# A change to a kernel

A Trainium2 kernel in Tile for eight cores. Each change is traced through the code before it is run; then its result is given, and at the end why.

## The inputs

From the reference program:

~~~python
D_MODEL = 1024
BATCH = 1
SEQ = 1024
DEPTH = 1
D_CONV = D_MODEL // 2
CONV_WIDTH = 31
M_INNER = D_MODEL // 2
M_HEADS = 4
M_HEAD_DIM = M_INNER // M_HEADS
QK_CONV_WIDTH = 4
CHUNK = 64
N_GROUPS = 4
E_PER_GROUP = 8
N_EXPERTS = N_GROUPS * E_PER_GROUP
TOP_K = 2
D_EXPERT = D_MODEL // 2
EXPERT_ROWS = 128
RMS_EPS = 1e-6
LN_EPS = 1e-5
IN_WIDTHS = (D_CONV, D_CONV, M_INNER, M_INNER, M_INNER, M_INNER, M_HEADS, M_HEADS, D_MODEL, D_MODEL)
D_IN = 2 * D_CONV + 4 * M_INNER + 2 * M_HEADS + 2 * D_MODEL
kernel_name = "hybrid_conformer_mlstm_hmoe_adaln"
_drawn_inputs = setup_float32
def setup_float32(seed: int = 0) -> dict:
    key = jax.random.key(0)
    ks = jax.random.split(key, 32)
    L, D = DEPTH, D_MODEL
    def nrm(k, shape, scale):
        return jax.random.normal(k, shape, jnp.float32) * scale
    b_if = jnp.concatenate([
        nrm(ks[6], (L, M_HEADS), 0.1),
        jnp.linspace(3.0, 6.0, M_HEADS, dtype=jnp.float32)[None, :] + nrm(ks[7], (L, M_HEADS), 0.1)], axis=-1)
    return {
        "x": nrm(ks[0], (BATCH, SEQ, D), 1.0),
        "c": nrm(ks[1], (BATCH, D), 1.0),
        "w_ada": nrm(ks[2], (L, D, 6 * D), 0.5 * D ** -0.5),
        "b_ada": nrm(ks[3], (L, 6 * D), 0.02),
        "g_norm1": 1.0 + nrm(ks[4], (L, D), 0.02),
        "w_in": nrm(ks[5], (L, D, D_IN), D ** -0.5),
        "b_if": b_if,
        "conv_dw_w": nrm(ks[8], (L, CONV_WIDTH, D_CONV), CONV_WIDTH ** -0.5),
        "conv_dw_b": nrm(ks[9], (L, D_CONV), 0.02),
        "conv_ln_g": 1.0 + nrm(ks[10], (L, D_CONV), 0.02),
        "conv_ln_b": nrm(ks[11], (L, D_CONV), 0.02),
        "w_conv_out": nrm(ks[12], (L, D_CONV, D), D_CONV ** -0.5),
        "qk_conv_w": nrm(ks[13], (L, QK_CONV_WIDTH, 2 * M_INNER), QK_CONV_WIDTH ** -0.5),
        "qk_conv_b": nrm(ks[14], (L, 2 * M_INNER), 0.02),
        "m_norm_g": 1.0 + nrm(ks[15], (L, M_INNER), 0.02),
        "w_m_out": nrm(ks[16], (L, M_INNER, D), M_INNER ** -0.5),
        "w_out": nrm(ks[17], (L, D, D), D ** -0.5),
        "g_norm2": 1.0 + nrm(ks[18], (L, D), 0.02),
        "w_rg": nrm(ks[19], (L, D, N_GROUPS), D ** -0.5),
        "b_rg": nrm(ks[20], (L, N_GROUPS), 0.01),
        "w_re": nrm(ks[21], (L, D, N_EXPERTS), D ** -0.5),
        "b_re": nrm(ks[22], (L, N_EXPERTS), 0.01),
        "w_e_gate": nrm(ks[23], (L, N_EXPERTS, D, D_EXPERT), D ** -0.5),
        "w_e_up": nrm(ks[24], (L, N_EXPERTS, D, D_EXPERT), D ** -0.5),
        "w_e_down": nrm(ks[25], (L, N_EXPERTS, D_EXPERT, D), D_EXPERT ** -0.5),
        "g_final": 1.0 + nrm(ks[26], (D,), 0.02),
    }
def setup_float32(seed=0):
    import zlib
    import numpy as np
    out = dict(_drawn_inputs(seed))
    spreads = {}
    factors = {'b_ada': 2.913,
     'g_norm1': 8.0,
     'conv_dw_b': 8.0,
     'conv_ln_g': 8.0,
     'conv_ln_b': 8.0,
     'qk_conv_b': 8.0,
     'm_norm_g': 8.0,
     'g_norm2': 5.55,
     'b_rg': 8.0,
     'b_re': 8.0,
     'g_final': 2.8}
    for name, (base, spread) in spreads.items():
        noise = np.random.default_rng([zlib.crc32(name.encode()), seed]).standard_normal(out[name].shape)
        drawn = base * np.exp(spread * noise) if base else spread * noise
        out[name] = __import__('jax').numpy.asarray(drawn.astype(out[name].dtype))
    for name, factor in factors.items():
        out[name] = (out[name] * factor).astype(out[name].dtype)
    return out
def setup_inputs():
    return {k: jnp.asarray(v).astype(jnp.bfloat16) for k, v in setup_float32(0).items()}
~~~

## The kernel

This version passes the check below. Parts that the changes do not touch are left out, as marked.

~~~python
import numpy as np
import concourse.bass as bass
from concourse import mybir
RG = [list(range(8))]
NEG = -1.0e30
def input_shard_spec():
    return {}
def _const_table():
    t = np.zeros((128, 384), np.float32)
    p = np.arange(128)
    t[:, 0:128] = np.eye(128)
    t[:, 128:256] = (p[:, None] <= p[None, :])
# ... lines 13 to 31 left out
def kernel(tc, ins, outs):
    nc = tc.nc
    bf, f32, f16, fr = (mybir.dt.bfloat16, mybir.dt.float32, mybir.dt.float16, mybir.dt.float32r)
    i32, u32 = mybir.dt.int32, mybir.dt.uint32
    AF, OP, AX = mybir.ActivationFunctionType, mybir.AluOpType, mybir.AxisListType
    V, S, G, T = nc.vector, nc.scalar, nc.gpsimd, nc.tensor
    ds = bass.ds
# ... lines 39 to 41 left out
    head = (pid >> 1).with_bounds(min_val=0, max_val=3)
    x, w_in = ins["x"], ins["w_in"]
    def bcast(ap, n):
        return ap.unsqueeze(len(ap.shape)).to_broadcast(list(ap.shape) + [n])
# ... lines 46 to 50 left out
    with (
        tc.sbuf_pool(name="keep", bufs=1) as K,
        tc.psum_pool(name="ps", bufs=8) as PS,
        tc.tile_pool(name="dr", bufs=1, space=bass.MemoryType.DRAM) as DR,
    ):
        def ps(shape, dt, name):
            return PS.tile(shape, dt, name=name, tag="b")
        F_ = tc.sbuf_pool(name="pf", bufs=1, side="right")
        PF = F_.__enter__()
        A = tc.sbuf_pool(name="pa", bufs=1)
        PA = A.__enter__()
        X_ = tc.sbuf_pool(name="px", bufs=1)
        PX = X_.__enter__()
        pidg = nc.gpsimd.partition_id()
        headg = (pidg >> 1).with_bounds(min_val=0, max_val=3)
# ... lines 66 to 68 left out
        def ld(dst, src, eng=None):
            return (eng or nc.sync).dma_start(out=dst, in_=src)
# ... lines 71 to 79 left out
        def ldw(o, n, c0, eng):
            return ld(wr[:, :, o:o + n], w_in[0][:, ds(c0, n)].rearrange("(k p) c -> p k c", p=128), eng)
# ... lines 82 to 90 left out
        for j in range(8):
            xt = PX.tile([128, 1024], bf, name="xt", bufs=7)
            xld.append(ld(xt[:], x[0][128 * j:128 * j + 128, :], nc.sync))
            xts.append(xt)
# ... lines 95 to 118 left out
        ld(bif8[:], ins["b_if"][0:1, :].to_broadcast([128, 8]))
        brt = PA.tile([128, 36], bf, name="brt")
        ld(brt[:, 0:4], ins["b_rg"][0:1, :].to_broadcast([128, 4]))
        ld(brt[:, 4:36], ins["b_re"][0:1, :].to_broadcast([128, 32]))
# ... lines 123 to 127 left out
        wts = []
        def load_expert(pool, e, offs=None):
            out, dmas = [], []
            for q, (nm, key, kt, n) in enumerate((("wg", "w_e_gate", 8, 512), ("wu", "w_e_up", 8, 512), ("wd", "w_e_down", 4, 1024))):
                kw = {} if offs is None else {"offset": offs + 8192 * q}
                t = pool.tile([128, kt, n], bf, name=f"{nm}{e}", **kw)
                src = ins[key][0][ds(pid + 8 * e, 1)].rearrange("o (k p) f -> p (o k) f", p=128)
                for h in range(2):
                    sl = slice(h * kt // 2, (h + 1) * kt // 2)
                    dmas.append(ld(t[:, sl, :], src[:, sl, :]))
                out.append(t)
            wts.append(out)
# ... lines 140 to 147 left out
        ybufs = [DR.tile([1024, 512], bf, name=f"ybuf{h}") for h in range(2)]
        zt = PA.tile([128, 64], bf, name="zt")
        V.memset(zt[:], 0.0)
        for yb in ybufs:
            ld(yb[:].rearrange("(p a) (b f) -> p (a b) f", p=128, f=64), zt[:].unsqueeze(1).to_broadcast([128, 64, 64]))
        idf, tri, stri = ct[:, 0:128], ct[:, 128:256], ct[:, 256:384]
        idb = K.tile([128, 128], bf, name="idb")
        V.tensor_copy(idb[:], idf)
        nhf = K.tile([128, 8], f32, name="nhf")
        V.memset(nhf[:], -0.5)
        def rsq(out, ms, n=1):
            G.tensor_tensor(out, ms, nhf[:, 0:n], op=OP.pow)
        cols = K.tile([128, 128], f32, name="cols")
        prc = ps([128, 8], bf, "prc")
        T.transpose(prc[:], rowsA[0:8, :], idb[0:8, 0:8])
# ... lines 163 to 173 left out
            pm = ps([128, n, 2], f32, "pm" + name)
# ... lines 175 to 187 left out
        T.transpose(pr[:], rowsA[:], idb[0:64, 0:64])
# ... lines 189 to 192 left out
        xT = PX.tile([128, 8, 1024], fr, name="xT")
        def x_tile(j):
            S.activation(junk[:], xts[j][:], AF.Square, accum_out=ss[:, j:j + 1])
            px = ps([128, 8, 128], bf, "px")
            for k in range(8):
                T.transpose(px[:, k, :], xts[j][:, 128 * k:128 * k + 128], idb[:])
            V.tensor_copy(xT[:, :, 128 * j:128 * j + 128], px[:])
        def rstd_half(h):
            c = slice(4 * h, 4 * h + 4)
            i = G.tensor_scalar(rstd[:, c], ss[:, c], 1.0 / 1024, 1e-6, op0=OP.mult, op1=OP.add)
# ... lines 203 to 205 left out
        def rbc_half(h):
            p1 = ps([128, 512], f32, "p1")
            for j4 in range(4):
                j = 4 * h + j4
                T.matmul(p1[:, 128 * j4:128 * j4 + 128], rstd[:, j:j + 1].to_broadcast([128, 128]), idf, start=True, stop=True)
            S.copy(rbc[:, 512 * h:512 * h + 512], p1[:])
# ... lines 212 to 225 left out
        V.tensor_tensor(ifm[:], wr[:, :, 832:840].rearrange("p k (a b) -> p k a b", a=2),
                        pts[:, 4:12].rearrange("p (a b) -> p a b", a=2).unsqueeze(1).to_broadcast([128, 8, 2, 4]), op=OP.mult)
        ifs = PA.tile([128, 8, 2], f32, name="ifs")
        V.tensor_reduce(ifs[:], ifm[:], axis=AX.X, op=OP.add)
# ... lines 230 to 236 left out
        for k in range(8):
            l = sh16[:, k:k + 1].to_broadcast([128, 128])
            T.matmul(pt_[:, 0:448], l, wr[:, k, 384:832], start=k == 0, stop=k == 7)
        for k in range(8):
            l = sh16[:, k:k + 1].to_broadcast([128, 128])
            T.matmul(pt_[:, 448:450], l, ifb[:, k, :], start=k == 0, stop=k == 7)
        S.copy(sht[:, 0:450], pt_[:])
# ... lines 244 to 248 left out
        V.tensor_copy(vt[:, :, 128:130], cst[:].unsqueeze(1).to_broadcast([128, 8, 2]))
        gsend = PA.tile([128, 8, 320], f16, name="gsend")
        ift = PA.tile([128, 8, 4], f32, name="ift")
        def setup_columns():
            prb = ps([128, 64], bf, "prb")
            T.transpose(prb[:], rowsB[:], idb[0:64, 0:64])
# ... lines 255 to 265 left out
            V.tensor_reduce(qkb[:], cols[:, 78:86].rearrange("p (g w) -> p g w", g=2), axis=AX.X, op=OP.add)
# ... lines 267 to 270 left out
            V.tensor_copy(dw2[:].rearrange("p (d c) -> p d c", d=2), dww[0:32, :].unsqueeze(1).to_broadcast([32, 2, 64]))
            T.matmul(pw[:], dw2[:], idb[0:32, 0:32], start=True, stop=True)
# ... lines 273 to 279 left out
            G.tensor_tensor(D[0:64], idf[0:64, 0:64].unsqueeze(1).to_broadcast([64, 16, 64]), bcast(wp[0:64, :], 64), op=OP.mult)
            G.tensor_tensor(D[64:128], idf[64:128, 64:128].unsqueeze(1).to_broadcast([64, 16, 64]), bcast(wp[64:128, :], 64), op=OP.mult)
            dqs = []
            for g in range(2):
                dq = PA.tile([128, 4, 128], f16, name=f"dq{g}")
                G.tensor_tensor(dq[:], idf.unsqueeze(1).to_broadcast([128, 4, 128]), bcast(cols[:, 78 + 4 * g:82 + 4 * g], 128), op=OP.mult)
                dqs.append(dq)
# ... lines 287 to 290 left out
        for j in range(8):
# ... lines 292 to 303 left out
            for k in range(8):
                T.matmul(pz[:], xT[:, k, 128 * j:128 * j + 128], wt[:, k, :], start=k == 0, stop=k == 7)
            zj = PX.tile([128, 452], f32, name="zj", bufs=2)
            V.scalar_tensor_tensor(zj[:], pz[:], rstd[:, j:j + 1], sht[:], op0=OP.mult, op1=OP.add)
            S.activation(gsend[:, j, :], zj[:, 128:448], AF.Tanh, scale=0.5)
            S.copy(vt[:, j, 0:128], zj[:, 0:128])
            G.tensor_copy(ift[:, j, :], zj[:, 448:452])
# ... lines 311 to 313 left out
        for h in range(2):
            hs = slice(512 * h, 512 * h + 512)
            pz = ps([128, 512], f32, "pz")
            for k in range(8):
                T.matmul(pz[:], wc[:, k, 256:384], xT[:, k, hs], start=k == 0, stop=k == 7)
            tz = PX.tile([128, 512], f32, name="tz", bufs=2)
            V.tensor_tensor(tz[:], pz[:], rbc[:, hs], op=OP.mult)
            tb = PX.tile([64, 512], f32, name="tb", bufs=2)
# ... lines 322 to 324 left out
            S.copy(U[64:128, 33 + 512 * h:545 + 512 * h], U[0:64, 32 + 512 * h:544 + 512 * h])
        qk = []
        for g in range(2):
            raw = PA.tile([128, 1032], f16, name=f"raw{g}")
            V.tensor_copy(raw[:, 0:8], nsh[:, g:g + 1].to_broadcast([128, 8]))
            qk.append(raw)
        def qk_half(g, h):
            pz = ps([128, 512], f32, "pz")
            for k in range(8):
                T.matmul(pz[:], wc[:, k, 128 * g:128 * g + 128], xT[:, k, 512 * h:512 * h + 512], start=k == 0, stop=k == 7)
# ... lines 335 to 338 left out
        V.tensor_reduce(bia[:], bsel[:], axis=AX.X, op=OP.add)
# ... lines 340 to 374 left out
        S.copy(csend[:], pcv[:])
        ptm = ps([8, 8], f32, "ptm")
        T.matmul(ptm[:], cm[:, 127:128].to_broadcast([8, 8]), idf[0:8, 0:8], start=True, stop=True)
# ... lines 378 to 380 left out
        sl = PA.tile([8, 8], f32, name="sl")
        V.tensor_scalar(sl[:], tri[0:8, 0:8], -1.0, 1.0, op0=OP.mult, op1=OP.add)
        V.tensor_tensor(tms[:], ptm[:], sl[:], op=OP.mult)
        pmx = PA.tile([8, 1], f32, name="pmx")
        V.tensor_reduce(pmx[:], tms[:], axis=AX.X, op=OP.max)
# ... lines 386 to 395 left out
        S.copy(nmb[:], pnm[:])
# ... lines 397 to 404 left out
        for a in range(2):
            V.tensor_tensor(dgA[:, a, :].rearrange("p (i t) -> p i t", i=4), nmb[:].rearrange("p (i t) -> p i t", i=4),
                            pt[:, 12 + 128 * a:140 + 128 * a].unsqueeze(1).to_broadcast([128, 4, 128]), op=OP.add)
        grcv = K.tile([128, 8, 320], f16, name="grcv")
        exch(grcv[:], gsend[:], "R p S f -> S p R f", "rearrange")
# ... lines 410 to 420 left out
        W_ = tc.sbuf_pool(name="pw", bufs=1, side="right", reuse_waits="tile")
        PW = W_.__enter__()
        Y_ = tc.sbuf_pool(name="py", bufs=1, reuse_waits="tile")
        PY = Y_.__enter__()
        wco = PW.tile([128, 4, 1024], bf, name="wco", offset=0)
        ld(wco[:], ins["w_conv_out"][0].rearrange("(k p) c -> p k c", p=128))
# ... lines 427 to 430 left out
        for s in range(8):
# ... lines 432 to 437 left out
            Es.append(E)
        qT = PA.tile([128, 512], f16, name="qT")
        kT = PA.tile([128, 1024], f16, name="kT")
        for g in range(2):
            dq = dqs[g]
            for h in range(2):
# ... lines 444 to 446 left out
                if g == 1:
                    S.activation(kT[:, 512 * h:512 * h + 512], pq[:], AF.Silu, bias=qkb[:, 1:2])
                else:
                    qs = PY.tile([128, 2, 2, 128], f32, name="qs", bufs=2)
                    S.activation(qs[:].rearrange("p a b c -> p (a b c)"), pq[:], AF.Silu, bias=qkb[:, 0:1])
                    q0 = PY.tile([128, 2, 128], f32, name="q0", bufs=2)
# ... lines 453 to 460 left out
            T.matmul(pS[:, 0:n], kT[:, 128 * s:128 * s + 128], qT[:, 128 * i0:512], start=True, stop=True)
            V.tensor_tensor(P[s][:], pS[:, 0:n], Es[s][:], op=OP.mult)
        hs_ = PY.tile([128, 8, 128], f32, name="hs_")
        pav = [ps([128, 2, 130], f32, "pav") for _ in range(2)]
        for i in range(4):
            for s in range(2 * i + 2):
                o = 128 * (i - s // 2)
                T.matmul(pav[i // 2][:, i % 2, :], P[s][:, o:o + 128], vt[:, s, :], start=s == 0, stop=s == 2 * i + 1)
        den = PY.tile([128, 4], f32, name="den")
        for a in range(2):
            V.tensor_copy(den[:, 2 * a:2 * a + 2], pav[a][:, :, 128])
        V.scalar_tensor_tensor(den[:], den[:], -1.0, den[:], op0=OP.mult, op1=OP.max)
        V.tensor_tensor(den[:], den[:], flo[:], op=OP.max)
        V.reciprocal(den[:], den[:])
        dpar = PY.tile([128, 2, 4], f32, name="dpar")
        for a in range(2):
            V.tensor_scalar(dpar[:, a, :], den[:], pts[:, 2 + a:3 + a], None, op0=OP.mult)
        for i in range(4):
            for a in range(2):
                if a:
                    S.activation(hs_[:, 2 * i + a, :], pav[i // 2][:, i % 2, 0:128], AF.Copy, scale=dpar[:, a, i:i + 1])
                else:
                    V.tensor_scalar(hs_[:, 2 * i + a, :], pav[i // 2][:, i % 2, 0:128], dpar[:, a, i:i + 1], None, op0=OP.mult)
        hrcv = K.tile([128, 8, 128], f32, name="hrcv")
        hwait = exch(hrcv[:], hs_[:], "R p S f -> S p R f", "rearrange")
        wrt = K.tile([128, 8, 36], f32, name="wrt")
        G.tensor_copy(wrt[:], wrt_b[:])
        brf = K.tile([128, 36], f32, name="brf")
        G.tensor_copy(brf[:], brt[:])
        Y_.__exit__(None, None, None)
        A.__exit__(None, None, None)
        K2_ = tc.sbuf_pool(name="keep2", bufs=1, reuse_waits="tile")
        K2 = K2_.__enter__()
        B_ = tc.sbuf_pool(name="pb", bufs=1, reuse_waits="tile")
        PB = B_.__enter__()
        after(load_expert(PW, 1, 40960), hwait)
        W2_ = tc.sbuf_pool(name="pw2", bufs=1, side="right", reuse_waits="tile")
        PW2 = W2_.__enter__()
        after(load_expert(PW2, 2), hwait)
        def row_bc(dst, m):
            for h in range(2):
                pb = ps([128, 512], f32, "pb")
                for k4 in range(4):
                    k = 4 * h + k4
                    T.matmul(pb[:, 128 * k4:128 * k4 + 128], bc[:, m, k:k + 1].to_broadcast([128, 128]), idf, start=True, stop=True)
                (S.copy if h else V.tensor_copy)(dst[:, 512 * h:512 * h + 512], pb[:])
# ... lines 507 to 512 stand in the diff
            V.bn_aggr(out, st[:])
        mv = PB.tile([128, 2], f32, name="mv")
        layer_stats(crcv[:].rearrange("p r c -> p (r c)"), 512, mv[:], "c")
        rs = PB.tile([128, 1], f32, name="rs")
        V.tensor_scalar(rs[:], mv[:, 1:2], 1e-5, None, op0=OP.add)
        rsq(rs[:], rs[:])
        un = PB.tile([128, 512], f32, name="un")
        V.tensor_scalar(un[:], crcv[:].rearrange("p r c -> p (r c)"), mv[:, 0:1], rs[:], op0=OP.subtract, op1=OP.mult)
        pu = ps([128, 4, 128], f32, "pu")
        uT = PB.tile([128, 4, 128], f32, name="uT")
        uh = PB.tile([128, 2, 4, 128], bf, name="uh")
        for k in range(4):
            T.transpose(pu[:, k, :], un[:, 128 * k:128 * k + 128], idf)
        for k in range(4):
# ... lines 527 to 532 stand in the diff
        mh = PB.tile([128, 4, 2], f32, name="mh")
        for h in range(4):
            layer_stats(hm[:, h, :], 128, mh[:, h, :], "h")
        rh = PB.tile([128, 4], f32, name="rh")
        V.tensor_scalar(rh[:], mh[:, :, 1], 1e-5, None, op0=OP.add)
        rsq(rh[:], rh[:], 4)
        for h in range(4):
            V.tensor_scalar(hm[:, h, :], hm[:, h, :], mh[:, h, 0:1], rh[:, h:h + 1], op0=OP.subtract, op1=OP.mult)
        ho = PB.tile([128, 512], f32, name="ho")
        V.scalar_tensor_tensor(ho[:].rearrange("p (r c) -> p r c", r=8), grcv[:, :, 256:320], 1.0,
                               hm[:].rearrange("p h c -> p (h c)").rearrange("p (r c) -> p r c", r=8), op0=OP.add, op1=OP.mult)
        ph = ps([128, 4, 128], f32, "ph")
        hT = PB.tile([128, 2, 4, 128], bf, name="hT")
        for k in range(4):
            T.transpose(ph[:, k, :], ho[:, 128 * k:128 * k + 128], idf)
        mg5 = PB.tile([128, 4], f32, name="mg5")
        V.tensor_scalar(mg5[:], cols[:, 72:76], 0.5, None, op0=OP.mult)
        V.tensor_tensor(hT[:, 0], ph[:], bcast(mg5[:], 128), op=OP.mult)
        for k in range(4):
            V.scalar_tensor_tensor(hT[:, 1, k, :], ph[:, k, :], mg5[:, k:k + 1], hT[:, 0, k, :], op0=OP.mult, op1=OP.subtract)
# ... lines 553 to 571 stand in the diff
            for k in range(4):
                T.transpose(pmT[:, k, :], mg[:, 512 * h + 128 * k:512 * h + 128 * k + 128], idf)
            (S.copy if h else V.tensor_copy)(mT[:, 4 * h:4 * h + 4, :], pmT[:])
        x1 = K2.tile([128, 1024], f32, name="x1")
        s22 = PB.tile([128, 2], f32, name="s22")
        for h in range(2):
            hs = slice(512 * h, 512 * h + 512)
            py = ps([128, 512], f32, "py")
            for k in range(8):
                T.matmul(py[:], mT[:, k, :], wout[:, k, hs], start=k == 0, stop=k == 7)
            V.tensor_tensor(x1[:, hs], py[:], row1[:, hs], op=OP.mult)
            V.tensor_tensor(x1[:, hs], x1[:, hs], xo[:, hs], op=OP.add)
            jk = PB.tile([128, 512], bf, name="jk")
            S.activation(jk[:], x1[:, hs], AF.Square, accum_out=s22[:, h:h + 1])
        s2 = PB.tile([128, 1], f32, name="s2")
        V.tensor_tensor(s2[:], s22[:, 0:1], s22[:, 1:2], op=OP.add)
        V.tensor_scalar(s2[:], s2[:], 1.0 / 1024, 1e-6, op0=OP.mult, op1=OP.add)
        rsq(s2[:], s2[:])
        h2 = PB.tile([128, 1024], f32, name="h2")
        V.tensor_scalar(h2[:, 0:512], x1[:, 0:512], s2[:], None, op0=OP.mult)
        S.activation(h2[:, 512:1024], x1[:, 512:1024], AF.Copy, scale=s2[:])
        h2T = PB.tile([128, 8, 128], f32, name="h2T")
        h2Tb = PB.tile([128, 8, 128], bf, name="h2Tb")
        for h in range(2):
            pmT = ps([128, 4, 128], f32, "pmT")
            for k in range(4):
                T.transpose(pmT[:, k, :], h2[:, 512 * h + 128 * k:512 * h + 128 * k + 128], idf)
            for k4 in range(4):
                k = 4 * h + k4
                if h:
                    S.activation(h2T[:, k, :], pmT[:, k4, :], AF.Identity, scale=bc[:, 1, k:k + 1], bias=bc[:, 2, k:k + 1])
                else:
                    V.tensor_scalar(h2T[:, k, :], pmT[:, k4, :], bc[:, 1, k:k + 1], bc[:, 2, k:k + 1], op0=OP.mult, op1=OP.add)
            G.tensor_copy(h2Tb[:, 4 * h:4 * h + 4, :], h2T[:, 4 * h:4 * h + 4, :])
        ph2 = ps([128, 8, 128], bf, "ph2")
        for k in range(8):
            T.transpose(ph2[:, k, :], h2Tb[:, k, :], idb[:])
        h2b = PB.tile([128, 1024], bf, name="h2b")
        S.copy(h2b[:], ph2[:].rearrange("p k c -> p (k c)"))
        h2all = DR.tile([1024, 1024], bf, name="h2all")
        exch(h2all[:], h2b[:], "R p f -> S (R p) f", "repeat")
        pl = ps([128, 36], f32, "pl")
        for k in range(8):
            T.matmul(pl[:], h2T[:, k, :], wrt[:, k, :], start=k == 0, stop=k == 7)
        lg = PB.tile([128, 36], f32, name="lg")
        V.tensor_tensor(lg[:], pl[:], brf[:], op=OP.add)
        gm = PB.tile([128, 1], f32, name="gm")
        V.tensor_reduce(gm[:], lg[:, 0:4], axis=AX.X, op=OP.max)
        oh = PB.tile([128, 4], f32, name="oh")
        V.tensor_scalar(oh[:], lg[:, 0:4], gm[:], None, op0=OP.is_equal)
        tg = PB.tile([128, 4], f32, name="tg")
        V.tensor_scalar(tg[:], lg[:, 0:4], gm[:], None, op0=OP.subtract)
        S.activation(tg[:], tg[:], AF.Tanh, scale=0.5)
        tq = PB.tile([128, 4], f32, name="tq")
        V.tensor_scalar(tq[:], tg[:], -1.0, 1.0, op0=OP.mult, op1=OP.add)
        V.reciprocal(tq[:], tq[:])
        V.scalar_tensor_tensor(tg[:], tg[:], 1.0, tq[:], op0=OP.add, op1=OP.mult)
        pg = PB.tile([128, 1], f32, name="pg")
        V.tensor_reduce(pg[:], tg[:], axis=AX.X, op=OP.add)
        V.reciprocal(pg[:], pg[:])
        pen = PB.tile([128, 4], f32, name="pen")
        V.tensor_scalar(pen[:], oh[:], -1.0, -NEG, op0=OP.add, op1=OP.mult)
        lm = PB.tile([128, 4, 8], f32, name="lm")
        V.tensor_tensor(lm[:], lg[:, 4:36].rearrange("p (g e) -> p g e", g=4), bcast(oh[:], 8), op=OP.mult)
        V.tensor_tensor(lm[:], lm[:], bcast(pen[:], 8), op=OP.add)
        lmf = lm[:].rearrange("p g e -> p (g e)")
        m8 = PB.tile([128, 8], f32, name="m8")
        V.max(m8[:], lmf)
        dd = PB.tile([128, 2], f32, name="dd")
        V.tensor_tensor(dd[:, 0:1], m8[:, 0:1], m8[:, 1:2], op=OP.subtract)
        V.tensor_scalar(dd[:, 1:2], dd[:, 0:1], -1.0, None, op0=OP.mult)
        S.activation(dd[:], dd[:], AF.Tanh, scale=0.5)
        V.tensor_scalar(dd[:], dd[:], 1.0, 0.5, op0=OP.add, op1=OP.mult)
        V.tensor_scalar(dd[:], dd[:], pg[:], None, op0=OP.mult)
        e1 = PB.tile([128, 32], f32, name="e1")
        e2 = PB.tile([128, 32], f32, name="e2")
        V.tensor_scalar(e1[:], lmf, m8[:, 0:1], dd[:, 0:1], op0=OP.is_equal, op1=OP.mult)
        V.tensor_scalar(e2[:], lmf, m8[:, 1:2], dd[:, 1:2], op0=OP.is_equal, op1=OP.mult)
        rsend = PB.tile([128, 8, 4], f32, name="rsend")
# ... lines 651 to 658 stand in the diff
        M_ = tc.sbuf_pool(name="pm", bufs=1, reuse_waits="tile")
        PC = M_.__enter__()
        iot = PC.tile([128, 640], f16, name="iot")
        G.iota(iot[:], pattern=[[1, 640]], base=0, channel_multiplier=0, allow_small_or_imprecise_dtypes=True)
        base = PC.tile([128, 4], f32, name="base")
        G.iota(base[:], pattern=[[128, 4]], base=1, channel_multiplier=0, allow_small_or_imprecise_dtypes=True)
        ones_b = PC.tile([128, 128], bf, name="ones_b")
        V.memset(ones_b[:], 1.0)
        stri_b = PC.tile([128, 128], bf, name="stri_b")
        V.tensor_copy(stri_b[:], stri)
        tw = PC.tile([128, 8, 9], bf, name="tw")
        G.iota(tw[:, :, 0], pattern=[[1, 8]], base=0, channel_multiplier=0, allow_small_or_imprecise_dtypes=True)
        G.iota(tw[:, :, 1], pattern=[[0, 8]], base=0, channel_multiplier=1, allow_small_or_imprecise_dtypes=True)
        G.memset(tw[:, :, 4], 1.0)
        ind = PC.tile([128, 8, 4], bf, name="ind")
        V.tensor_scalar(ind[:], rw[:], 0.0, None, op0=OP.is_gt)
        prk = ps([128, 9, 4], f32, "prk")
        T.matmul(prk[:, 0:8, :], stri_b[:], ind[:], start=True, stop=False)
        for j in range(7):
            T.matmul(prk[:, j + 1:8, :], ones_b[:], ind[:, j, :].unsqueeze(1).to_broadcast([128, 7 - j, 4]), start=False, stop=j == 6)
        for j in range(8):
            T.matmul(prk[:, 8, :], ones_b[:], ind[:, j, :], start=j == 0, stop=j == 7)
        wtok = PC.tile([128, 8], f32, name="wtok")
        V.tensor_reduce(wtok[:], rw[:], axis=AX.X, op=OP.add)
        V.tensor_copy(tw[:, :, 2], wtok[:])
        V.tensor_tensor(tw[:, :, 3], wtok[:], tw[:, :, 2], op=OP.subtract)
        G.tensor_copy(tw[:, :, 5:9], ind[:])
        rks = PC.tile([128, 9, 4], f32, name="rks")
        V.tensor_copy(rks[:], prk[:])
        rk = rks[:, 0:8, :]
        t0 = PC.tile([128, 8, 4], f32, name="t0")
        t1_ = PC.tile([128, 8, 4], f32, name="t1_")
        isx = PC.tile([128, 8, 4], f32, name="isx")
        slot = PC.tile([128, 8], f32, name="slot")
        slx = PC.tile([128, 8], f32, name="slx")
        V.scalar_tensor_tensor(isx[:], rk, 128.0, ind[:], op0=OP.is_ge, op1=OP.mult)
        V.scalar_tensor_tensor(t0[:], rk, 128.0, ind[:], op0=OP.is_lt, op1=OP.mult)
        V.tensor_tensor(t1_[:], rk, base[:].unsqueeze(1).to_broadcast([128, 8, 4]), op=OP.add)
        V.tensor_tensor(t0[:], t0[:], t1_[:], op=OP.mult)
        V.tensor_reduce(slot[:], t0[:], axis=AX.X, op=OP.add)
        V.tensor_scalar(slot[:], slot[:], -1.0, None, op0=OP.add)
# ... lines 700 to 718 stand in the diff
        V.tensor_tensor(isx[:], isx[:], t1_[:], op=OP.mult)
# ... lines 720 to 869 stand in the diff
                        V.tensor_scalar(ys[:], pd[:], wsl[:, e:e + 1], None, op0=OP.mult)
                    i = scatter(ys, h, ius, e)
                    for o in scat[h]:
                        tc.declare_no_dep(i.ins, o.ins, reason="the experts of a core serve disjoint tokens")
                    scat[h].append(i)
                incs.append(cc.remote_dma_broadcast_einops(yrs[h][:], ybufs[h][:].rearrange("(s p) f -> p s f", p=128), remote_sem=cc.sems[h], rearrange="R p S f -> S p R f"))
            for h in range(2):
                cc.wait_inc(cc.sems[h], incs[h], acquire=[yrs[h][:]])
        M_.__exit__(None, None, None)
        D_ = tc.sbuf_pool(name="pd", bufs=1, reuse_waits="tile")
        PC = D_.__enter__()
        x2 = PC.tile([128, 1024], f32, name="x2")
        s33 = PC.tile([128, 2], f32, name="s33")
        for h in range(2):
            hs = slice(512 * h, 512 * h + 512)
            pyr = ps([128, 512], f32, "pyr")
            for r in range(8):
                T.matmul(pyr[:], idb[:], yrs[h][:, r, :], start=r == 0, stop=r == 7)
            V.tensor_tensor(x2[:, hs], pyr[:], gtb[:, 0, hs], op=OP.mult)
            V.tensor_tensor(x2[:, hs], x2[:, hs], x1[:, hs], op=OP.add)
            jk2 = PC.tile([128, 512], bf, name="jk2")
            S.activation(jk2[:], x2[:, hs], AF.Square, accum_out=s33[:, h:h + 1])
        s3 = PC.tile([128, 1], f32, name="s3")
        V.tensor_tensor(s3[:], s33[:, 0:1], s33[:, 1:2], op=OP.add)
        V.tensor_scalar(s3[:], s3[:], 1.0 / 1024, 1e-6, op0=OP.mult, op1=OP.add)
        rsq(s3[:], s3[:])
        ob = PC.tile([128, 1024], bf, name="ob")
        V.scalar_tensor_tensor(ob[:], x2[:], s3[:], gtb[:, 1, :], op0=OP.mult, op1=OP.mult)
        oall = PC.tile([128, 8, 1024], bf, name="oall")
        exch(oall[:], ob[:], "R p f -> S p R f", "repeat")
        ld(outs[0][0].rearrange("(r p) d -> p r d", p=128), oall[:])
        D_.__exit__(None, None, None)
        K2_.__exit__(None, None, None)
        W2_.__exit__(None, None, None)
        W_.__exit__(None, None, None)
        F_.__exit__(None, None, None)
~~~

## The check

Each version is built for the chip and then run in the instruction-level simulator with its race detector on. The run must end, and the outputs must be finite and agree with the reference within bounds. A version can fail by a data race, a semaphore race, a deadlock, NaN or inf, wrong values, a read of memory that it has not written, or a refusal by the build. The simulator fills memory that was never written with NaN and refuses most reads of bytes that still belong to an earlier tile. Tile gives a tile its slot at its first write; tiles of one tag take their slots in the order in which the code first writes them, while other ready work may be reordered; a deadlock over slots is found when the kernel is built.

## Change 1, to the kernel above

~~~diff
--- before.py
+++ after.py
@@ -507,6 +507,8 @@
         gtb = K2.tile([128, 2, 1024], f32, name="gtb")
         row1 = PB.tile([128, 1024], f32, name="row1")
         row_bc(row1[:], 0)
+        row_bc(gtb[:, 0], 3)
+        row_bc(gtb[:, 1], 4)
         def layer_stats(src, n, out, name):
             st = PB.tile([128, 6], f32, name="bn" + name, bufs=2)
             V.bn_stats(st[:], src)
@@ -527,6 +529,16 @@
             S.activation(uT[:, k, :], pu[:, k, :], AF.Silu, scale=cols[:, 64 + k:65 + k], bias=cols[:, 68 + k:69 + k])
         V.tensor_copy(uh[:, 0], uT[:])
         V.tensor_tensor(uh[:, 1], uT[:], uh[:, 0], op=OP.subtract)
+        t1s = []
+        for h in range(2):
+            hs = slice(512 * h, 512 * h + 512)
+            pya = ps([128, 512], f32, "pya")
+            for k in range(8):
+                T.matmul(pya[:], uh[:, k // 4, k % 4, :], wco[:, k % 4, hs], start=k == 0, stop=k == 7)
+            t1 = PB.tile([128, 512], f32, name="t1", bufs=2)
+            V.scalar_tensor_tensor(t1[:].rearrange("p (r c) -> p r c", r=2), grcv[:, 2 * h:2 * h + 2, 0:256], 1.0,
+                                   pya[:].rearrange("p (r c) -> p r c", r=2), op0=OP.add, op1=OP.mult)
+            t1s.append(t1)
         hm = PB.tile([128, 4, 128], f32, name="hm")
         hv = hrcv[:].rearrange("p (h a) c -> p h a c", a=2)
         V.tensor_tensor(hm[:], hv[:, :, 0, :], hv[:, :, 1, :], op=OP.add)
@@ -553,19 +565,13 @@
         mg = PB.tile([128, 1024], f32, name="mg")
         for h in range(2):
             hs = slice(512 * h, 512 * h + 512)
-            pya = ps([128, 512], f32, "pya")
-            for k in range(8):
-                T.matmul(pya[:], uh[:, k // 4, k % 4, :], wco[:, k % 4, hs], start=k == 0, stop=k == 7)
-            t1 = PB.tile([128, 512], f32, name="t1", bufs=2)
-            V.scalar_tensor_tensor(t1[:].rearrange("p (r c) -> p r c", r=2), grcv[:, 2 * h:2 * h + 2, 0:256], 1.0,
-                                   pya[:].rearrange("p (r c) -> p r c", r=2), op0=OP.add, op1=OP.mult)
             pyb = ps([128, 512], f32, "pyb")
             for k in range(8):
                 T.matmul(pyb[:], hT[:, k // 4, k % 4, :], wmo[:, k % 4, hs], start=k == 0, stop=k == 7)
             t2 = PB.tile([128, 512], f32, name="t2", bufs=2)
             V.scalar_tensor_tensor(t2[:].rearrange("p (r c) -> p r c", r=2), grcv[:, 4 + 2 * h:6 + 2 * h, 0:256], 1.0,
                                    pyb[:].rearrange("p (r c) -> p r c", r=2), op0=OP.add, op1=OP.mult)
-            G.tensor_tensor(mg[:, hs], t1[:], t2[:], op=OP.add)
+            G.tensor_tensor(mg[:, hs], t1s[h][:], t2[:], op=OP.add)
         mT = PB.tile([128, 8, 128], fr, name="mT")
         for h in range(2):
             pmT = ps([128, 4, 128], f32, "pmT")
@@ -651,8 +657,6 @@
         V.tensor_tensor(rsend[:].rearrange("p s e -> p e s"), e1[:].rearrange("p (e s) -> p e s", e=4), e2[:].rearrange("p (e s) -> p e s", e=4), op=OP.add)
         rw = K2.tile([128, 8, 4], f32, name="rw")
         wi = exch(rw[:], rsend[:], "R p S f -> S p R f", "rearrange")
-        row_bc(gtb[:, 0], 3)
-        row_bc(gtb[:, 1], 4)
         w3 = load_expert(PF, 3, 0)
         after(w3[2:], wi)
         B_.__exit__(None, None, None)
@@ -700,19 +704,67 @@
         oh = PC.tile([128, 8, 512], bf, name="oh")
         for j in range(8):
             V.tensor_scalar(oh[:, j, :], iot[:, 0:512], slot[:, j:j + 1], None, op0=OP.is_equal)
+        def index(p_, n, iug, ius, wsl, name, tiles=None):
+            sl, ix = tiles or (PC.tile([128, n, 9], f32, name="sl" + name), PC.tile([128, n], f32, name="ix" + name))
+            V.tensor_copy(sl[:], p_)
+            V.scalar_tensor_tensor(ix[:], sl[:, :, 0], 128.0, sl[:, :, 1], op0=OP.mult, op1=OP.add)
+            V.tensor_copy(iug[:], ix[:])
+            V.tensor_scalar(ix[:], ix[:], 2048.0, None, op0=OP.add)
+            V.scalar_tensor_tensor(ix[:], sl[:, :, 4], -2048.0, ix[:], op0=OP.mult, op1=OP.add)
+            V.tensor_copy(ius[:], ix[:])
+            V.tensor_tensor(wsl[:], sl[:, :, 2], sl[:, :, 3], op=OP.add)
+            return sl
+        def fetch(iug, c, name, bufs=1, xg=None):
+            xg = xg or PC.tile([128, 1024], bf, name=name, bufs=bufs)
+            G.indirect_dma_start(out=xg[:], out_offset=None, in_=h2all[:], in_offset=bass.IndirectOffsetOnAxis(ap=iug[:, c:c + 1], axis=0))
+            return xg
+        def scatter(ys, h, ius, c):
+            return G.indirect_dma_start(out=ybufs[h][:], out_offset=bass.IndirectOffsetOnAxis(ap=ius[:, c:c + 1], axis=0),
+                                        in_=ys[:], in_offset=None, bounds_check=1023, oob_is_err=False)
+        def turn(xg, name, eng, bufs=1, xT=None):
+            pxg = ps([128, 8, 128], bf, "pxg")
+            for k in range(8):
+                T.transpose(pxg[:, k, :], xg[:, 128 * k:128 * k + 128], idb[:])
+            xT = xT or PC.tile([128, 8, 128], bf, name=name, bufs=bufs)
+            eng(xT[:], pxg[:])
+            return xT
+        def gate_up(e, xT, mask, name, bufs=1):
+            wg, wu, wd = wts[e]
+            pg_ = ps([128, 512], f32, "pg_")
+            pu_ = ps([128, 512], f32, "pu_")
+            for (w, p_) in ((wg, pg_), (wu, pu_)):
+                for k in range(8):
+                    T.matmul(p_[:], xT[:, k, :], w[:, k, :], start=k == 0, stop=k == 7)
+            sg = PC.tile([128, 512], f32, name="sg" + name, bufs=bufs)
+            S.activation(sg[:], pg_[:], AF.Silu)
+            hb = PC.tile([128, 512], bf, name="hb" + name, bufs=bufs)
+            if mask is None:
+                V.tensor_tensor(hb[:], sg[:], pu_[:], op=OP.mult)
+            else:
+                V.scalar_tensor_tensor(hb[:], sg[:], mask, pu_[:], op0=OP.mult, op1=OP.mult)
+            return hb
+        def turn_h(hb, hT, eng):
+            phb = ps([128, 4, 128], bf, "phb")
+            for f in range(4):
+                T.transpose(phb[:, f, :], hb[:, 128 * f:128 * f + 128], idb[:])
+            eng(hT, phb[:])
+        iug = PC.tile([128, 4], u32, name="iug")
+        ius = PC.tile([128, 4], u32, name="ius")
+        wsl = PC.tile([128, 4], f32, name="wsl")
+        pi = ps([128, 4, 9], f32, "pi")
+        for e in range(4):
+            for j in range(8):
+                T.matmul(pi[:, e, :], oh[:, j, 128 * e:128 * e + 128], tw[:, j, :], start=j == 0, stop=j == 7)
+        index(pi[:], 4, iug, ius, wsl, "m")
+        xgs = [fetch(iug, e, "xg", 4) for e in range(4)]
         ov = PC.tile([128, 5], f32, name="ov")
         V.memset(ov[:, 0:1], 0.0)
         V.tensor_scalar(ov[:, 1:5], rks[:, 8, :], -128.0, 0.0, op0=OP.add, op1=OP.max)
-        cn = PC.tile([1, 8], f32, name="cn")
-        V.tensor_scalar(cn[:, 0:4], ov[0:1, 1:5], 0.0, None, op0=OP.is_gt)
+        cni = PC.tile([1, 8], i32, name="cni")
+        V.tensor_copy(cni[:, 0:4], ov[0:1, 1:5])
         for e in range(1, 4):
             V.tensor_tensor(ov[:, e + 1:e + 2], ov[:, e + 1:e + 2], ov[:, e:e + 1], op=OP.add)
-        V.tensor_scalar(cn[:, 4:5], ov[0:1, 4:5], 0.0, None, op0=OP.is_gt)
-        for e in range(3, -1, -1):
-            V.scalar_tensor_tensor(cn[:, e:e + 1], cn[:, e + 1:e + 2], 2.0, cn[:, e:e + 1], op0=OP.mult, op1=OP.add)
-        V.tensor_copy(cn[:, 1:2], ov[0:1, 4:5])
-        cni = PC.tile([1, 2], i32, name="cni")
-        V.tensor_copy(cni[:], cn[:, 0:2])
+        V.tensor_copy(cni[:, 4:5], ov[0:1, 4:5])
         ovb = PC.tile([128, 4], f32, name="ovb")
         V.tensor_scalar(ovb[:], ov[:, 0:4], -127.0, None, op0=OP.add)
         V.tensor_tensor(t1_[:], rk, ovb[:].unsqueeze(1).to_broadcast([128, 8, 4]), op=OP.add)
@@ -720,150 +772,72 @@
         V.tensor_reduce(slx[:], isx[:], axis=AX.X, op=OP.add)
         V.tensor_scalar(slx[:], slx[:], -1.0, None, op0=OP.add)
         ohx = PC.tile([128, 8, 128], bf, name="ohx")
-        slx2 = PC.tile([128, 8], f32, name="slx2")
-        V.tensor_copy(slx2[:], slx[:])
-        RM = [T.shape_register(e) for e in range(4)]
-        RO = [T.shape_register(4 + e) for e in range(4)]
-        RD = T.shape_register(8)
-        def index(p_, n, iug, ius, wsl, c):
-            sl = PC.tile([128, 4, 9], f32, name="sl", bufs=2)
-            V.tensor_copy(sl[:, 0:n, :], p_)
-            ix = PC.tile([128, 4], f32, name="ix", bufs=2)
-            V.scalar_tensor_tensor(ix[:, 0:n], sl[:, 0:n, 0], 128.0, sl[:, 0:n, 1], op0=OP.mult, op1=OP.add)
-            V.tensor_copy(iug[:, c:c + n], ix[:, 0:n])
-            V.tensor_tensor(wsl[:, c:c + n], sl[:, 0:n, 2], sl[:, 0:n, 3], op=OP.add)
-            V.tensor_scalar(ix[:, 0:n], ix[:, 0:n], 2048.0, None, op0=OP.add)
-            V.scalar_tensor_tensor(ix[:, 0:n], sl[:, 0:n, 4], -2048.0, ix[:, 0:n], op0=OP.mult, op1=OP.add)
-            V.tensor_copy(ius[:, c:c + n], ix[:, 0:n])
-            return sl
-        def fetch(iug, c, name, bufs):
-            xg = PC.tile([128, 1024], bf, name=name, bufs=bufs)
-            G.indirect_dma_start(out=xg[:], out_offset=None, in_=h2all[:], in_offset=bass.IndirectOffsetOnAxis(ap=iug[:, c:c + 1], axis=0))
-            return xg
-        def turn(xg, dst, eng):
-            pxg = ps([128, 8, 128], bf, "pxg")
-            for k in range(8):
-                T.transpose(pxg[:, k, :], xg[:, 128 * k:128 * k + 128], idb[:])
-            eng(dst, pxg[:])
-        def masks(sl, name):
-            mk = PC.tile([128, 4], bf, name="mk" + name)
-            V.tensor_copy(mk[:], sl[:, 0, 5:9])
-            pk = ps([128, 4, 128], f32, "pk")
+        xt_ = (PC.tile([128, 1], u32, name="ugx"), PC.tile([128, 1], u32, name="usx"), PC.tile([128, 1], f32, name="wsx"))
+        slb = (PC.tile([128, 1, 9], f32, name="slx_"), PC.tile([128, 1], f32, name="ixx"))
+        xgx = PC.tile([128, 1024], bf, name="xgx")
+        xTx = PC.tile([128, 8, 128], bf, name="xTx")
+        ya = PC.tile([128, 1024], f32, name="ya")
+        def xindex(sx):
+            for j in range(8):
+                V.tensor_scalar(ohx[:, j, :], iot[:, 0:128], sx[:, j:j + 1], None, op0=OP.is_equal)
+            pix = ps([128, 1, 9], f32, "pi")
+            for j in range(8):
+                T.matmul(pix[:, 0, :], ohx[:, j, :], tw[:, j, :], start=j == 0, stop=j == 7)
+            sl = index(pix[:], 1, *xt_, "x", slb)
+            return xt_, sl, fetch(xt_[0], 0, None, xg=xgx)
+        def xblock(t, sl, xg, cnts):
+            xT = turn(xg, None, V.tensor_copy, xT=xTx)
+            V.memset(ya[:], 0.0)
+            def one(e):
+                hb = gate_up(e, xT, sl[:, 0, 5 + e:6 + e], "x")
+                hT = PC.tile([128, 4, 128], bf, name="hTx")
+                turn_h(hb, hT[:], V.tensor_copy)
+                for h in range(2):
+                    hs = slice(512 * h, 512 * h + 512)
+                    pd = ps([128, 512], f32, "pd")
+                    for f in range(4):
+                        T.matmul(pd[:], hT[:, f, :], wts[e][2][:, f, hs], start=f == 0, stop=f == 3)
+                    V.scalar_tensor_tensor(ya[:, hs], pd[:], t[2][:], ya[:, hs], op0=OP.mult, op1=OP.add)
             for e in range(4):
-                T.matmul(pk[:, e, :], mk[:, e:e + 1].to_broadcast([128, 128]), idb[:], start=True, stop=True)
-            mrow = PC.tile([128, 4, 128], bf, name="mrow" + name)
-            V.tensor_copy(mrow[:], pk[:])
-            return mrow
-        def scatter(ys, h, ius, c):
-            return G.indirect_dma_start(out=ybufs[h][:], out_offset=bass.IndirectOffsetOnAxis(ap=ius[:, c:c + 1], axis=0),
-                                        in_=ys[:], in_offset=None, bounds_check=1023, oob_is_err=False)
-        nov = nc.values_load(cni[0:1, 1:2], min_val=0, max_val=1024)
-        with tc.If(nov > 128):
-            with tc.For_i(128, nov, 128):
-                V.tensor_scalar(slx2[:], slx2[:], -128.0, None, op0=OP.add)
-                for j in range(8):
-                    V.tensor_scalar(ohx[:, j, :], iot[:, 0:128], slx2[:, j:j + 1], None, op0=OP.is_equal)
-                pi = ps([128, 1, 9], f32, "pi")
-                for j in range(8):
-                    T.matmul(pi[:, 0, :], ohx[:, j, :], tw[:, j, :], start=j == 0, stop=j == 7)
-                fug = PC.tile([128, 1], u32, name="fug")
-                fus = PC.tile([128, 1], u32, name="fus")
-                fws = PC.tile([128, 1], f32, name="fws")
-                mrow = masks(index(pi[:], 1, fug, fus, fws, 0), "f")
-                xg = fetch(fug, 0, "xg", 5)
-                fT = PC.tile([128, 8, 128], bf, name="fT")
-                turn(xg, fT[:], V.tensor_copy)
-                fh = PC.tile([128, 4, 4, 128], bf, name="fh")
-                for e in range(4):
-                    wg, wu, wd = wts[e]
-                    pg_ = ps([128, 4, 128], f32, "pg_")
-                    pu_ = ps([128, 4, 128], f32, "pu_")
-                    for (w, p_) in ((wg, pg_), (wu, pu_)):
-                        for f in range(4):
-                            for k in range(8):
-                                T.matmul(p_[:, f, :], w[:, k, 128 * f:128 * f + 128], fT[:, k, :], start=k == 0, stop=k == 7)
-                    sg = PC.tile([128, 2, 256], f32, name="sg", bufs=2)
-                    sgv = sg[:].rearrange("p a (b c) -> p (a b) c", b=2)
-                    S.activation(sgv, pg_[:], AF.Silu)
-                    V.tensor_tensor(sgv, sgv, pu_[:], op=OP.mult)
-                    V.tensor_tensor(fh[:, e], sgv, mrow[:, e, :].unsqueeze(1).to_broadcast([128, 4, 128]), op=OP.mult)
-                for h in range(2):
-                    pd = ps([128, 512], f32, "pd")
-                    for q in range(16):
-                        T.matmul(pd[:], fh[:, q // 4, q % 4, :], wts[q // 4][2][:, q % 4, 512 * h:512 * h + 512], start=q == 0, stop=q == 15)
-                    ys = PC.tile([128, 512], bf, name="ys", bufs=5)
-                    V.tensor_scalar(ys[:], pd[:], fws[:], None, op0=OP.mult)
-                    scatter(ys, h, fus, 0)
-        iug = PC.tile([128, 5], u32, name="iug")
-        ius = PC.tile([128, 5], u32, name="ius")
-        wsl = PC.tile([128, 5], f32, name="wsl")
-        pi = ps([128, 4, 9], f32, "pi")
+                if cnts is None:
+                    one(e)
+                else:
+                    with tc.If(cnts[e] > 0):
+                        one(e)
+            for h in range(2):
+                ys = PC.tile([128, 512], bf, name="ysx", bufs=2)
+                S.copy(ys[:], ya[:, 512 * h:512 * h + 512])
+                scatter(ys, h, t[1], 0)
+        first = xindex(slx)
+        cnts = [nc.values_load(cni[0:1, e:e + 1], min_val=0, max_val=1024) for e in range(4)]
+        nov = nc.values_load(cni[0:1, 4:5], min_val=0, max_val=1024)
+        hall = PC.tile([128, 4, 4, 128], bf, name="oh")
+        xTs, hbs = [], []
+        xTs.append(turn(xgs[0], "xT", V.tensor_copy, 2))
         for e in range(4):
-            for j in range(8):
-                T.matmul(pi[:, e, :], oh[:, j, 128 * e:128 * e + 128], tw[:, j, :], start=j == 0, stop=j == 7)
-        index(pi[:], 4, iug, ius, wsl, 0)
-        xgs = [fetch(iug, 0, "xg", 5)]
-        ohm = PC.tile([128, 8, 128], bf, name="ohm")
-        for j in range(8):
-            V.tensor_scalar(ohm[:, j, :], iot[:, 0:128], slx[:, j:j + 1], None, op0=OP.is_equal)
-        pix = ps([128, 1, 9], f32, "pi")
-        for j in range(8):
-            last = T.matmul(pix[:, 0, :], ohm[:, j, :], tw[:, j, :], start=j == 0, stop=j == 7)
-        slq = index(pix[:], 1, iug, ius, wsl, 4)
-        xgx = fetch(iug, 4, "xg", 5)
-        for e in range(1, 4):
-            xgs.append(fetch(iug, e, "xg", 5))
-        mrow = masks(slq, "m")
-        word = nc.values_load(cni[0:1, 0:1], engines=[mybir.EngineType.PE], min_val=0, max_val=31)
-        for e in range(4):
-            n_e = ((word >> e) & 1) + 1
-            T.move_shape([RM[e], RO[e]], [[(1, 128), (128 * (4 - e), n_e)], [(1, 128), (128, n_e)]])
-        T.move_shape([RD], [[(1, ((word >> 4) & 1) * 510 + 2)]])
-        xT5 = PC.tile([128, 8, 5, 128], bf, name="xT5")
-        turn(xgs[0], xT5[:, :, 0, :], V.tensor_copy)
-        turn(xgx, xT5[:, :, 4, :], S.copy)
-        turn(xgs[1], xT5[:, :, 1, :], V.tensor_copy)
-        hbs = []
-        hball = PC.tile([128, 4, 4, 2, 128], bf, name="oh")
-        for e in range(4):
-            wg, wu, wd = wts[e]
-            hb = hball[:, e]
-            for f2 in range(2):
-                pg_ = ps([128, 2, 2, 128], f32, "pg_")
-                pu_ = ps([128, 2, 2, 128], f32, "pu_")
-                for (w, p_) in ((wg, pg_), (wu, pu_)):
-                    for f in range(2):
-                        fo = 128 * (2 * f2 + f)
-                        for k in range(8):
-                            o_, m_ = p_[:, f], xT5[:, k, e:5:4 - e, :]
-                            if k:
-                                o_, m_ = o_.shape_from_register(RO[e]), m_.shape_from_register(RM[e])
-                            T.matmul(o_, w[:, k, fo:fo + 128], m_, start=k == 0, stop=k == 7)
-                sg = PC.tile([128, 2, 256], f32, name="sg", bufs=2)
-                S.activation(sg[:], pg_[:].rearrange("p a b c -> p a (b c)"), AF.Silu)
-                V.tensor_tensor(hb[:, 2 * f2:2 * f2 + 2].rearrange("p a b c -> p a (b c)"), sg[:], pu_[:].rearrange("p a b c -> p a (b c)"), op=OP.mult)
-            G.tensor_tensor(hb[:, :, 1, :], hb[:, :, 1, :], mrow[:, e, :].unsqueeze(1).to_broadcast([128, 4, 128]), op=OP.mult)
-            hbs.append(hb)
-            if e < 2:
-                turn(xgs[e + 2], xT5[:, :, e + 2, :], V.tensor_copy)
+            if e < 3:
+                xTs.append(turn(xgs[e + 1], "xT", S.copy if e == 0 else V.tensor_copy, 2))
+            hbs.append(gate_up(e, xTs[e], None, "", 2))
+            if e:
+                turn_h(hbs[e - 1], hall[:, e - 1], V.tensor_copy)
+        with tc.If(nov > 0):
+            xblock(*first, cnts)
+            with tc.If(nov > 128):
+                with tc.For_i(128, nov, 128):
+                    V.tensor_scalar(slx[:], slx[:], -128.0, None, op0=OP.add)
+                    xblock(*xindex(slx), None)
+        turn_h(hbs[3], hall[:, 3], V.tensor_copy)
         yrs = [PW.tile([128, 8, 512], bf, name=f"yr{h}", offset=8192 * h) for h in range(2)]
         scat = [[], []]
         with tc.collective(replica_groups=RG, shared_outs=[yrs[0][:], yrs[1][:]], sems=2) as cc:
             incs = []
             for h in range(2):
                 hs = slice(512 * h, 512 * h + 512)
-                for e in range(5):
-                    ys = PC.tile([128, 512], bf, name="ys", bufs=5)
+                for e in range(4):
+                    ys = PC.tile([128, 512], bf, name="ys", bufs=4)
                     pd = ps([128, 512], f32, "pd")
-                    if e < 4:
-                        for f in range(4):
-                            T.matmul(pd[:], hbs[e][:, f, 0, :], wts[e][2][:, f, hs], start=f == 0, stop=f == 3)
-                    else:
-                        for q in range(16):
-                            o_, m_ = pd[:], wts[q // 4][2][:, q % 4, hs]
-                            if q:
-                                o_, m_ = o_.shape_from_register(RD), m_.shape_from_register(RD)
-                            T.matmul(o_, hbs[q // 4][:, q % 4, 1, :], m_, start=q == 0, stop=q == 15)
+                    for f in range(4):
+                        T.matmul(pd[:], hall[:, e, f, :], wts[e][2][:, f, hs], start=f == 0, stop=f == 3)
                     if e % 2:
                         S.activation(ys[:], pd[:], AF.Copy, scale=wsl[:, e:e + 1])
                     else:
~~~

### Trace

1. The diff, in order.
 - `row_bc(gtb[:, 0], 3)` and `row_bc(gtb[:, 1], 4)` move up beside `row_bc(row1[:], 0)`; they touch `bc`, PSUM tag `b` and `gtb` in K2.
 - The `pya` matmuls and `t1` move in front of `hm`; both `t1` tiles live in the list `t1s`, with `bufs=2`.
 - `mg` reads `t1s[h]`.
 - `index`, `fetch`, `scatter`, `turn`, `gate_up` and `turn_h` become helpers. The four main gathers are issued before the overflow arithmetic.
 - `cni` grows to `[1, 8]`: entries 0..3 hold per-expert overflow and entry 4 holds the total.
 - The shape-register path disappears. `xindex` and `xblock` handle overflow under `tc.If(nov > 0)`, with inner Ifs and a `For_i`.
 - `hall` takes tag `oh`; the final loop has four experts and `ys` has 4 buffers.

2. Is `bc[:, 3]` or `bc[:, 4]` written between the new place and the old one? The lines between are all printed or in the diff, and none writes `bc`. Its writer is in left-out lines, but it comes before both places. Each `row_bc` takes two one-bank `pb` tiles, evacuated by V for h=0 and S for h=1. `gtb` was declared here already, so only its lifetime changes. Closed.

3. The early `pya`: it reads `uh[:, 0]` and `uh[:, 1]`, written by `V.tensor_copy(uh[:, 0], uT[:])` and the subtract just above. `wco` was loaded before, and `grcv` is not rewritten. For h=0 and h=1, `t1` takes slots 0 and 1; both readers, `G.tensor_tensor(mg[:, hs], t1s[h][:], t2[:])`, come later and no third `t1` exists. GpSimd reads only SBUF there, as the Trainium skill's PSUM page requires. No waiting cycle arises.

4. Main index. `pi` is `[128, 4, 9]` f32, 144 bytes of one bank. Each e runs eight matmuls to the end before e+1 starts. The PSUM page says `first_mm` clears bits and leaves data, so finished groups survive. `sl` is written whole, and `ix` = 128·j + p. `iug` is copied before `ix` is changed. For a used slot, ix + 2048 - 2048·1 is the row. For an empty slot, 2048 exceeds `bounds_check=1023` and is dropped. `iug`, `ius`, `wsl` now have 4 columns, and the last loop uses e=0..3. Consistent.

5. Counts. `V.tensor_copy(cni[:, 0:4], ov[0:1, 1:5])` stands before the cumulative loop, so entries 0..3 are the separate overflows. For overflow 10, 0, 5, 0 the loop gives ov[1..4] = 10, 10, 15, 15, and `cni[4]` = 15. `ovb` uses ov[0..3] = 0, 10, 10, 15, minus 127: rank 128 of expert 0 gives 1, then `slx` = 0; rank 128 of expert 2 gives 11, then slot 10. Tokens without overflow get -1. The unwritten `cni[5..7]` are never loaded.

6. Slots in the main pipeline. `xT` has 2: trip 0 holds xTs[0] and [1]; trip 1 writes xTs[2] into the slot that `gate_up(0)` has read; trip 2 writes xTs[3] after `gate_up(1)`. `hb` has 2: hbs[2] needs hbs[0], read by `turn_h` in trip 1 after `gate_up(1)`; hbs[3] needs hbs[1], read in trip 2. Every reader that frees a slot stands before the write that needs it. `hall` under tag `oh` needs the old one-hot tile released; its last reader is the `pi` matmuls above. Each PSUM tile under tag `b` is evacuated by an instruction that follows at once, so eight banks suffice.

7. `gate_up` shapes: stationary `xT[:, k, :]` is 128 by 128, moving `w[:, k, :]` is 512 wide, and the output is exactly 2 KiB, one bank. `hb` is token-major, and `turn_h` transposes bf16 to bf16 as rows f by tokens; `hall[:, e, f, :]` is then a proper stationary operand. The V multiply has one PSUM input (`pu_`), with `sg` in SBUF, which is legal.

8. Overflow block. `first = xindex(slx)` writes `ohx`, `slb`, `xt_` and `xgx` outside the If. In the block `ya` is zeroed before any conditional `one(e)`, so a skipped expert leaves defined bytes. The mask `sl[:, 0, 5 + e:6 + e]` is a float32 `[128, 1]` scalar; a row of another expert gives zero. `ya` accumulates in f32, with one PSUM input `pd`. Trip 128: `slx` loses 128, `ohx`, `sl`, `xt_` and `xgx` are rewritten. Can the rewrite of `ius` overtake the earlier scatter that reads it? The tiles are the same objects, so the dependency is tracked, and the back edge is a barrier. With nov = 128 the loop is skipped; with 129 it runs once.

9. Are scatters ordered? Experts of one core serve disjoint tokens, but overflow scatters and main scatters write the same `ybufs`. `declare_no_dep` covers only entries in `scat[h]`, and overflow scatters are not in it. The first main scatter of each `h` waits for them, and main and overflow scatters write different rows: the main slots take ranks below 128, the overflow slots ranks from 128 on. `remote_dma_broadcast_einops` follows all scatters. This closes.

10. If nov = 0, `xgx` is gathered and read only inside the skipped If. `slx` = -1 makes `iug` 0, a valid row. The release of `xgx` depends on its writing DMA as well as the skipped readers; the printed lines show no missing order before `D_` reuses the bytes, though the If's bookkeeping is not printed.

11. `xg or PC.tile(...)` tests a tile's truth value; nothing printed makes it false. Space per partition in PC: out go `xT5` 10240, `fh` 4096, `fT` 2048, `ohm` 2048, two `mrow` 2048, one `xg` 2048 and one `ys` 1024, about 23.5 KB. In come `xT` 4096, `ya` 4096, `xgx`, `xTx`, `sgx`, `hb` and `ysx` at 2048 each, `hbx` and `hTx` 1024 each, about 20.5 KB. The pool shrinks.

12. Weighing: no step ended in a failure. The riskiest new access is the set of tiles shared between the If and its loop (`xgx`, `ya`, `xt_`); tracked dependencies on the same objects, and `V.memset(ya[:], 0.0)` ahead of the conditional sums, close it. The remaining doubt is how nested Ifs handle slots and waits. The forecast is a pass.

Verdict before the run: it passes the check (chance of passing: 75 in 100).

### Result

The version passed the check.

## Why change 1 passed

A near version deadlocked:

~~~text
concourse.bass_interp.DeadlockException: Deadlock detected!
Tile slxm_2009 (needed by I-1974, BassTileConditionalBlock from kernel.py::823) is waiting for a slot of tag 'slxm' (without tag= or offset=, a tile's tag is its name) of pool 'pm' (bufs=1); all of that tag's slots are held by slxm_1548.
If the tiles on a line above must be live at the same time, raise bufs= for their tag or give some of them another tag.
Core 0 deadlocked waiting for tile slot slxm_2009 (space=SB, bytes=8192, tag=Some("slxm_pm_1391")) in instruction I-1974
~~~

From that version to this one (the hunks that bear on the fault; one other is left out):

~~~diff
--- before.py
+++ after.py
@@ -705,8 +705,7 @@
         for j in range(8):
             V.tensor_scalar(oh[:, j, :], iot[:, 0:512], slot[:, j:j + 1], None, op0=OP.is_equal)
-        def index(p_, n, iug, ius, wsl, name, bufs=1):
-            sl = PC.tile([128, n, 9], f32, name="sl" + name, bufs=bufs)
+        def index(p_, n, iug, ius, wsl, name, tiles=None):
+            sl, ix = tiles or (PC.tile([128, n, 9], f32, name="sl" + name), PC.tile([128, n], f32, name="ix" + name))
             V.tensor_copy(sl[:], p_)
-            ix = PC.tile([128, n], f32, name="ix" + name, bufs=bufs)
             V.scalar_tensor_tensor(ix[:], sl[:, :, 0], 128.0, sl[:, :, 1], op0=OP.mult, op1=OP.add)
             V.tensor_copy(iug[:], ix[:])
@@ -716,6 +715,6 @@
             V.tensor_tensor(wsl[:], sl[:, :, 2], sl[:, :, 3], op=OP.add)
             return sl
-        def fetch(iug, c, name, bufs=1):
-            xg = PC.tile([128, 1024], bf, name=name, bufs=bufs)
+        def fetch(iug, c, name, bufs=1, xg=None):
+            xg = xg or PC.tile([128, 1024], bf, name=name, bufs=bufs)
             G.indirect_dma_start(out=xg[:], out_offset=None, in_=h2all[:], in_offset=bass.IndirectOffsetOnAxis(ap=iug[:, c:c + 1], axis=0))
             return xg
@@ -773,6 +772,11 @@
         V.tensor_reduce(slx[:], isx[:], axis=AX.X, op=OP.add)
         V.tensor_scalar(slx[:], slx[:], -1.0, None, op0=OP.add)
-        def xindex(sx, name):
-            ohx = PC.tile([128, 8, 128], bf, name="ohx" + name)
+        ohx = PC.tile([128, 8, 128], bf, name="ohx")
+        xt_ = (PC.tile([128, 1], u32, name="ugx"), PC.tile([128, 1], u32, name="usx"), PC.tile([128, 1], f32, name="wsx"))
+        slb = (PC.tile([128, 1, 9], f32, name="slx_"), PC.tile([128, 1], f32, name="ixx"))
+        xgx = PC.tile([128, 1024], bf, name="xgx")
+        xTx = PC.tile([128, 8, 128], bf, name="xTx")
+        ya = PC.tile([128, 1024], f32, name="ya")
+        def xindex(sx):
             for j in range(8):
                 V.tensor_scalar(ohx[:, j, :], iot[:, 0:128], sx[:, j:j + 1], None, op0=OP.is_equal)
@@ -780,10 +784,8 @@
             for j in range(8):
                 T.matmul(pix[:, 0, :], ohx[:, j, :], tw[:, j, :], start=j == 0, stop=j == 7)
-            t = (PC.tile([128, 1], u32, name="ug" + name), PC.tile([128, 1], u32, name="us" + name), PC.tile([128, 1], f32, name="ws" + name))
-            sl = index(pix[:], 1, t[0], t[1], t[2], "x" + name)
-            return t, sl, fetch(t[0], 0, "xgx" + name)
-        def xblock(t, sl, xg, name, cnts):
-            xT = turn(xg, "xTx" + name, V.tensor_copy)
-            ya = PC.tile([128, 1024], f32, name="ya" + name)
+            sl = index(pix[:], 1, *xt_, "x", slb)
+            return xt_, sl, fetch(xt_[0], 0, None, xg=xgx)
+        def xblock(t, sl, xg, cnts):
+            xT = turn(xg, None, V.tensor_copy, xT=xTx)
             V.memset(ya[:], 0.0)
             def one(e):
@@ -807,5 +809,5 @@
                 S.copy(ys[:], ya[:, 512 * h:512 * h + 512])
                 scatter(ys, h, t[1], 0)
-        first = xindex(slx, "m")
+        first = xindex(slx)
         cnts = [nc.values_load(cni[0:1, e:e + 1], min_val=0, max_val=1024) for e in range(4)]
         nov = nc.values_load(cni[0:1, 4:5], min_val=0, max_val=1024)
@@ -820,9 +822,9 @@
                 turn_h(hbs[e - 1], hall[:, e - 1], V.tensor_copy)
         with tc.If(nov > 0):
-            xblock(*first, "m", cnts)
+            xblock(*first, cnts)
             with tc.If(nov > 128):
                 with tc.For_i(128, nov, 128):
                     V.tensor_scalar(slx[:], slx[:], -128.0, None, op0=OP.add)
-                    xblock(*xindex(slx, "m"), "m", None)
+                    xblock(*xindex(slx), None)
         turn_h(hbs[3], hall[:, 3], V.tensor_copy)
         yrs = [PW.tile([128, 8, 512], bf, name=f"yr{h}", offset=8192 * h) for h in range(2)]
~~~

The easiest place to break is the overflow data that crosses the conditional. `first = xindex(slx)` fills the data outside `tc.If(nov > 0)`. `xblock(*first, cnts)` reads it inside, and `xblock(*xindex(slx), None)` fills it again inside the nested loop.

In the near version each `xindex` call made its own tiles, with `name="sl" + name` and `bufs=1`, so both calls used tag `slxm`. The message says that `slxm_2009`, needed by `I-1974`, a `BassTileConditionalBlock`, waits for the slot held by `slxm_1548`. Only these two calls make a tile of that tag, so `slxm_1548` is the outer call's tile. Its mask `sl[:, 0, 5 + e:6 + e]` is read inside `tc.If(nov > 0)`, so it is released only after that block, while `I-1974`, the nested `tc.If(nov > 128)`, needs the slot. That an If is scheduled as one unit is the rule of the framework; the wait comes from the message.

The tiles `us`, `ws` and `xgx` of the near version crossed the same way and would likely have blocked too (not run).

Here `slb`, `xt_` and `xgx` are made once before the If. `sl, ix = tiles or (...)` and `xg = xg or ...` reuse them, so the loop rewrites the same tiles and asks for no second slot. The order of those rewrites is then by tracked dependencies.

On a chip. No chip run of this version is shown, and a pass in the simulator leaves that open.

The trace in hindsight. The forecast was right. Step 8 decided it with "The tiles are the same objects", but it used this only for the order between a scatter and the rewrite of `ius`. It did not ask whether a second tile of one tag would be needed while the first is live across the If. Step 12 left "how nested Ifs handle slots and waits" open; the pass settles that doubt for this code, and the near version shows it was the real one.

Step 6 is false in "evacuated by an instruction that follows at once": in `gate_up` the eight `pu_` matmuls stand between the last `pg_` matmul and its Silu.

Step 9 is too wide in "follows all scatters": the broadcast of `ybufs[0]` stands before the four scatters of h=1, which write only `ybufs[1]`, so nothing is lost.

Step 1 is loose in "become helpers": the removed lines show that `index`, `fetch`, `scatter` and `turn` were helpers already; only `gate_up` and `turn_h` are new.

Step 10 rested on unprinted bookkeeping of the If.

To carry over. When code inside an If or its nested loop refills data that was first filled outside and is read inside, check whether the refill makes a new tile of a tag with `bufs=1` or rewrites the existing tile.
